# A change to a kernel

A Trainium2 kernel in raw Bass for eight cores. Each change is traced through the code before it is run; then its result is given, and at the end why.

## The inputs

From the reference program:

~~~python
D_MODEL = 1024
BATCH = 1
SEQ = 512
DEPTH = 1
DEC_BATCH = 8
DEC_SEQ = 4
PAST_LEN = 4096
PAGE_SIZE = 128
S5_WIDTH = D_MODEL // 2
S5_GROUP = 16
S5_GROUPS = S5_WIDTH // S5_GROUP
S5_STATE = 64
RET_HEADS = 4
RET_DK = D_MODEL // 8
RET_DV = D_MODEL // 8
RET_WIDTH = RET_HEADS * RET_DV
RET_CHUNK = 128
MIX_WIDTH = S5_WIDTH + RET_WIDTH
IN_WIDTH = S5_WIDTH + RET_HEADS * (2 * RET_DK + 2 * RET_DV)
IN_SPLITS = (S5_WIDTH,
             S5_WIDTH + RET_HEADS * RET_DK,
             S5_WIDTH + 2 * RET_HEADS * RET_DK,
             S5_WIDTH + 2 * RET_HEADS * RET_DK + RET_WIDTH)
D_FF = ((8 * D_MODEL // 3 + 255) // 256) * 256
N_MOD = 9
ROPE_BASE = 10000.0
EPS = 1e-6
kernel_name = 'hymba_s5_retnet_macaron_adaln_step'
~~~

The reference program's inputs, by name, type and shape, before any split over the cores:

~~~text
x_prompt: float32 [1, 512, 1024]
x_sample: float32 [8, 4, 1024]
state_ssm_re: float32 [1, 8, 32, 64]
state_ssm_im: float32 [1, 8, 32, 64]
state_ret: float32 [1, 8, 4, 128, 128]
c_prompt: float32 [1, 1024]
c_sample: float32 [8, 1024]
w_ada: float32 [1, 1024, 9216]
b_ada: float32 [1, 9216]
norm_ffn1: float32 [1, 1024]
ffn1_w_in: float32 [1, 1024, 5632]
ffn1_w_out: float32 [1, 2816, 1024]
norm_mix: float32 [1, 1024]
w_in_mix: float32 [1, 1024, 2560]
s5_lambda_re: float32 [1, 32, 64]
s5_lambda_im: float32 [1, 32, 64]
s5_log_dt: float32 [1, 32]
s5_b_re: float32 [1, 32, 64, 16]
s5_b_im: float32 [1, 32, 64, 16]
s5_c_re: float32 [1, 32, 16, 64]
s5_c_im: float32 [1, 32, 16, 64]
s5_d: float32 [1, 512]
s5_w_glu: float32 [1, 512, 1024]
w_out_mix: float32 [1, 1024, 1024]
norm_ffn2: float32 [1, 1024]
ffn2_w_in: float32 [1, 1024, 5632]
ffn2_w_out: float32 [1, 2816, 1024]
w_ada_final: float32 [1024, 2048]
b_ada_final: float32 [2048]
norm_final: float32 [1024]
~~~

## The kernel

This version passes the check below. Parts that the changes do not touch are left out, as marked.

~~~python
from contextlib import ExitStack
import numpy as np
import concourse.bass as bass
from concourse import mybir
F32, F32R = mybir.dt.float32, mybir.dt.float32r
ALU, ACT = mybir.AluOpType, mybir.ActivationFunctionType
AX = mybir.AxisListType
P = 128
CORES = 8
D_MODEL, SEQ, DEC_BATCH, NS, PAST_LEN = 1024, 512, 8, 4, 4096
D_FF = ((8 * D_MODEL // 3 + 255) // 256) * 256
EPS = 1e-6
TOK = 512
OS, GB = 80, 8
# ... lines 15 to 17 left out
HALF = TOK // 2
DT = D_MODEL // P
FT = D_FF // P
HT = FT // 2
HEADS, DK, DV, HD = 4, P, P, 64
CT, NT = 4, 16
NC_ = 2
SLOT = 2048
RAW, HI = 3, 2
BANKS = 6
MOD_TILES = 11 * DT
SH1, SC1, G1, SH2, SC2, G2, SH3, SC3, G3, SHF, SCF = range(0, MOD_TILES, DT)
HALVES = (1, 0)
UP, DOWN = [0, HT + DT], [HT, 2 * HT + DT]
PROJ = 2 * (HT + DT)
PU, PK, PQ, PV, PG = range(PROJ, PROJ + 10, 2)
GLU = PROJ + 10
# ... lines 35 to 41 stand in the diff
ADA_DVE = [m for m in range(MOD_TILES) if m not in ADA_PE]
ADA_CHUNKS = len(ADA_DVE) // 2
ADA_LAST = 1
# ... lines 45 to 49 left out
def layout(*parts):
    at, out = 0, {}
# ... lines 52 to 61 left out
def ada_share(j, i):
# ... lines 63 to 65 left out
    lo, hi = (4 * ADA_CHUNKS * sum(room[:m]) // sum(room) for m in (n, n + 1))
    mid = (lo + hi + 1) // 2 if i < HT else hi
    return range(lo, mid), range(mid, hi)
class Steps:
    def __init__(self, eng, sem):
        self.eng, self.sem, self.k = eng, sem, 0
    def mark(self, ins):
        ins.then_inc(self.sem, 1)
        self.k += 1
    def wait(self):
        self.eng.wait_ge(self.sem, self.k)
    def step(self, ins):
        self.mark(ins)
        self.wait()
def build(nc, a):
    with ExitStack() as ctx:
        def sb(name, shape, dt=F32):
            return ctx.enter_context(nc.sbuf_tensor(name, shape, dt))
        def sem(name):
            return ctx.enter_context(nc.semaphore(name))
        def overlay(parts):
            out = []
            with ExitStack() as life:
                for name, shape, dt in parts:
                    out.append(life.enter_context(nc.sbuf_tensor(name, shape, dt)))
            return out
        x = sb("x", [P, DT, TOK])
        x_g = sb("x_g", [P, DT, GB])
        h_g = sb("h_g", [P, DT, GB])
# ... lines 95 to 107 stand in the diff
        s5t = sb("s5t", [P, 8, NT])
        r48, r128 = sb("r48", [P, NT]), sb("r128", [P, NT])
        l48, l128, enter = sb("l48", [P, 2, NT]), sb("l128", [P, 2, NT]), sb("enter", [P, 2, 2, NT])
        h_in, v_in, c4, c8 = sb("h_in", [P, 2, NT]), sb("v_in", [P, 2, 2, NT]), sb("c4", [P, 4, NT]), sb("c8", [P, 4, 2, NT])
        ssm_out = sb("ssm_out", [P, 2, NT, 3])
        rms = sb("rms", [P, 4])
        eps_t, zero = sb("eps_t", [P, 1]), sb("zero", [P, 2])
        epsm = sb("epsm", [P, HEADS, 2])
# ... lines 116 to 138 stand in the diff
        h32 = [sb(f"h32_{s}", [P, TOK]) for s in range(2)]
        sb("z_end", [P, TOK])
        sq, ssq = tmp, h32[0]
        nt_ring = h32[1]
        ada_pe = overlay([(f"ada_pe{i}", [P, SLOT], F32) for i in range(4)]) + late_slots
        _, nt = overlay([("ada_pe_", [P, 2, SLOT], F32), ("nt", [P, DT, TOK], F32)])
        ut, kt, vt, u4, prod, rot = overlay([("ut", [P, 4, 512], F32), ("kt", [P, 4, 512], F32), ("vt", [P, 4, 512], F32),
                                             ("u4", [P, CT, 4, OS], F32), ("prod", [P, 4 * 4 * OS], F32), ("rot", [P, 3, NT // 2, OS], F32)])
# ... lines 147 to 167 stand in the diff
        tok = [acc[i // 2][:, i % 2] for i in range(4)]
        own_a, own_b = acc[2][:, 0], acc[2][:, 1]
        pn0, pn1 = pn[:, 0], pn[:, 1]
        key = [own_a, own_b, pn0, pn1]
# ... lines 172 to 177 left out
        def own4(ap):
            return ap[:, 0:HEADS * OS].rearrange("p (c n) -> p c n", c=HEADS)
        ident = prmv("ident")
# ... lines 181 to 187 stand in the diff
        hi_ready, lo_ready, hi_first, lo_first = (sem(n) for n in ("hi_ready", "lo_ready", "hi_first", "lo_first"))
        acc_ready, freed_act, freed_dve = sem("acc_ready"), sem("freed_act"), sem("freed_dve")
        hid_hi_ready, hid_lo_ready = sem("hid_hi_ready"), sem("hid_lo_ready")
        sq_ready, sq_used, ssq_ready, ms_ready, root_ready, factor_ready, spread_ready = (sem(n) for n in (
            "sq_ready", "sq_used", "ssq_ready", "ms_ready", "root_ready", "factor_ready", "spread_ready"))
        x_ready, half_acc_ready, x_half_ready, sq_half_ready, nt_ready, h_hi_ready, h_lo_ready, hs_ready, hs_hi_ready, hs_lo_ready, nf_ready = (sem(n) for n in (
            "x_ready", "half_acc_ready", "x_half_ready", "sq_half_ready", "nt_ready", "h_hi_ready", "h_lo_ready", "hs_ready", "hs_hi_ready", "hs_lo_ready", "nf_ready"))
        eps_ready, shift_ready, s5_exp, s5_angle, s5_trig, pow_ready, table_ready = (sem(n) for n in (
            "eps_ready", "shift_ready", "s5_exp", "s5_angle", "s5_trig", "pow_ready", "table_ready"))
        rpow_ready, lamp_ready, bb_ready, turned, turn_read, lc_ready = (sem(n) for n in (
            "rpow_ready", "lamp_ready", "bb_ready", "turned", "turn_read", "lc_ready"))
        tok_ready, half_done, own_ready, tok_read, kt_ready, v_ready = (sem(n) for n in (
            "tok_ready", "half_done", "own_ready", "tok_read", "kt_ready", "v_ready"))
        own_rows_ready, own_turned, uo_ready, u4_clear, bu_done, bu_read, m_done, m_read, scanned = (sem(n) for n in (
            "own_rows_ready", "own_turned", "uo_ready", "u4_clear", "bu_done", "bu_read", "m_done", "m_read", "scanned"))
        xo_ready, y_done, y_ready, gelu_ready, ssm_ready = (sem(n) for n in (
            "xo_ready", "y_done", "y_ready", "gelu_ready", "ssm_ready"))
        swapped, rope_done, qd_ready, g_ready = (sem(n) for n in ("swapped", "rope_done", "qd_ready", "g_ready"))
        kturn, ko_ready, s_done, s_ready, sc_done, scm_ready, o_done, mv_ready, hrstd_ready, on_ready, onturn, r_ready = (sem(n) for n in (
            "kturn", "ko_ready", "s_done", "s_ready", "sc_done", "scm_ready", "o_done", "mv_ready", "hrstd_ready", "on_ready", "onturn", "r_ready"))
# ... lines 208 to 230 stand in the diff
        def used(c):
            if c < PROJ:
                j, i = divmod(c, HT + DT)
                return acc_ready, UNITS * j + (2 * i + 2 if i < HT else 2 * HT + i - HT + 1)
            if c < GLU:
# ... lines 236 to 248 left out
        def ring(t, cols):
            at = HALF * (t % 2)
            return nt_ring[:, at + cols.start % HALF:at + HALF]
        def bank(n):
            return acc[n % BANKS // 2][:, n % 2]
        def half_bank(m, s):
            return bank(2 * UNITS - DT + m + 2 * s)
        def unit_freed(n):
            j, i = divmod(n, UNITS)
            if i < 2 * HT and i % 2 == 0:
                return freed_act, HT * j + i // 2 + 1
# ... lines 260 to 265 stand in the diff
            return slice(HALF * q, HALF * (q + 1))
        block = ctx.enter_context(nc.Block())
        @block.sync
        def _(sp):
            def load_ada(i):
                if i >= 2:
                    sp.wait_ge(ada_done, i - 1)
                sp.dma_start(ada[i % 2][:], a["ada"][i].rearrange("p (t k) -> p t k", t=2)).then_inc(ada_in[i % 2], 16)
            def load_ada_pe(i):
                sp.dma_start(ada_pe[i][:], a["ada_pe"][i]).then_inc(ada_pe_in[i], 16)
            def source(c):
# ... lines 277 to 279 left out
                for first, name in ((DOWN2, "down2"), (UP2, "up2"), (OUT, "out"), (GLU, "glu"), (PROJ, "proj")):
                    if c >= first:
                        return a[name][c - first]
            def load_chunk(c):
# ... lines 284 to 295 stand in the diff
                src = source(c)
                sp.dma_start(buffer(c)[:, 0:src.shape[1]], src).then_inc(arrived(c)[0], 16)
            sp.dma_start(prm[:], a["prm"]).then_inc(prm_in, 16)
            for i in range(4):
                load_ada_pe(i)
            sp.dma_start(x[:], a["x"].rearrange("p (t n) -> p t n", t=DT)).then_inc(x_in, 16)
            sp.dma_start(x_g[:], a["x_g"].rearrange("p (t n) -> p t n", t=DT)).then_inc(x_in, 16)
# ... lines 303 to 306 left out
            sp.dma_start(c_row[:], a["c"].rearrange("p (c k) -> p c k", c=NC_)).then_inc(c_in, 16)
            load_chunk(2)
            sp.dma_start(lc[:], a["s5_c"].rearrange("p (t r c) -> p t r c", t=NT, r=2)).then_inc(lc_in, 16)
            ada_next = 0
            def load_ada_until(products):
                nonlocal ada_next
                while ada_next < ADA_CHUNKS and 4 * (ada_next - 1) <= products:
# ... lines 314 to 320 stand in the diff
                load_ada_until(after.stop)
                if c == DOWN[0]:
                    sp.dma_start(cst[:], a["cst"]).then_inc(cst_in, 16)
# ... lines 324 to 336 stand in the diff
                sp.dma_start(a["y"][:, half * b:half * (b + 1)], y_out[:, 4 * b:4 * b + 4].rearrange("p t n -> p (t n)")).then_inc(stored, 16)
            sp.wait_ge(stored, 64)
        @block.gpsimd
        def _(pool):
# ... lines 341 to 376 left out
            pool.sem_inc(pow_ready, 1)
# ... lines 378 to 380 left out
            pool.sem_inc(table_ready, 1)
            def lo_half(t, s):
                pool.wait_ge(h_hi_ready, DT * (1 + s) + t + 1)
                cols = half_cols(HALVES[s])
                tt(hl[:, t, 1, cols], ring(t, cols), hl[:, t, 0, cols].bitcast(F32), ALU.subtract).then_inc(h_lo_ready, 1)
# ... lines 386 to 395 left out
        def _(act):
            st = Steps(act, act_step)
            fn = nc.scalar.activation
            def copy(out, in_, scale=1.0):
                return fn(out, in_, ACT.Copy, scale=scale)
            def split_hi(c):
# ... lines 402 to 406 left out
                at, n = 0, HT * P if c < PROJ and c % (HT + DT) >= HT else SLOT
                if c == PU + 1:
                    at = SLOT // 2
# ... lines 410 to 416 left out
            def square_half(m, s):
                act.wait_ge(x_half_ready, 2 * s + m - DT + 3)
                act.wait_ge(sq_used, DT + m - 1)
                cols = half_cols(HALVES[s])
# ... lines 421 to 433 left out
            def hi_half(t, s):
                act.wait_ge(nt_ready, DT * (1 + s) + t + 1)
                cols = half_cols(HALVES[s])
# ... lines 437 to 534 left out
            def mask_u(t):
                copy(ut[:, t], tok[t], scale=cstv("valid")[:, t:t + 1]).then_inc(tok_read, 1)
            act.wait_ge(tok_ready, 1)
            mask_u(2)
            mask_u(3)
            act.wait_ge(tok_ready, 2)
            copy(own_rows[0:OS], tok[0][0:OS]).then_inc(own_rows_ready, 1)
# ... lines 542 to 548 left out
            copy(u_o[:], own4(tok[3])).then_inc(uo_ready, 1)
            act.wait_ge(tok_ready, 3)
            for t in range(4):
                copy(kt[:, t], key[t]).then_inc(kt_ready, 1)
            def read_rotary(to, swapped_to, src):
                copy(to[:], own4(src))
                copy(swapped_to[0:HD], own4(src)[HD:P])
                copy(swapped_to[HD:P], own4(src)[0:HD]).then_inc(swapped, 1)
            split_hi(PV)
            act.wait_ge(own_turned, 2)
            read_rotary(k_o, swp_k, own_a)
            split_hi(PV + 1)
            act.wait_ge(own_ready, 1)
            read_rotary(q_o, swp, own_b)
            act.wait_ge(tok_ready, 4)
# ... lines 564 to 629 stand in the diff
            st = Steps(dve, dve_step)
            v = nc.vector
# ... lines 632 to 653 left out
            def sum_squares(j, m):
                dve.wait_ge(sq_ready, DT * j + m + 1)
                if m == 1:
                    tt(ssq[:], sq[0][:], sq[1][:], ALU.add).then_inc(sq_used, 2)
                elif m > 1:
                    dve.wait_ge(sq_used, DT * j + m)
                    tt(ssq[:], ssq[:], sq[m % 2][:], ALU.add).then_inc(sq_used, 1)
                if m == DT - 1:
                    dve.wait_ge(sq_used, DT * (j + 1))
                    dve.sem_inc(ssq_ready, 1)
            def residual_group(m, src):
                return stt(out=x_g[:, m], in0=src[:, 0:GB], scalar=mod[:, G1 + m, 1:2], in1=x_g[:, m], op0=ALU.mult, op1=ALU.add)
            def residual_half(m, s):
                n, q = 2 * UNITS - DT + m, HALVES[s]
                dve.wait_ge(*((half_acc_ready, m - DT + 3) if s == 0 else (acc_ready, n + 1)))
                cols = half_cols(q)
# ... lines 670 to 673 left out
                if s == 1:
                    dve.sem_inc(freed_dve, 1)
                dve.sem_inc(x_half_ready, 1)
            def sum_half(m, s):
                cols = token_half(HALVES[s])
# ... lines 679 to 693 left out
            def scale_half(t, s):
                cols = half_cols(HALVES[s])
# ... lines 696 to 964 left out
            st.wait()
            dve.sem_inc(scanned, 1)
            split_lo(PV + 1)
            for b in range(2):
# ... lines 969 to 976 left out
                dve.sem_inc(xo_ready, 1)
            st.mark(v.tensor_copy(ssm_out[:, :, :, 0:2], z[:, :, :, NS - 1:NS + GB:GB]))
            v.tensor_copy(ssm_out[:, :, :, 2], z[:, :, :, OS - 1]).then_inc(ssm_ready, 1)
# ... lines 980 to 1001 left out
            dve.sem_inc(rope_done, 1)
# ... lines 1003 to 1005 left out
            for w in range(2):
                tt(q_dec[w][:], q_o[:], dec[:, w], ALU.mult).then_inc(qd_ready, 1)
# ... lines 1008 to 1028 stand in the diff
            st.wait()
            for h in range(HEADS):
                ins = v.bn_aggr(mv[0:OS, h], stat[0:OS, h])
# ... lines 1032 to 1034 left out
            dve.wait_ge(hrstd_ready, 1)
            dve.wait_ge(mv_ready, 1)
            st.wait()
# ... lines 1038 to 1057 stand in the diff
                st.step(tt(s_new[:, w].rearrange("p (h v) -> p h v", h=HEADS), s0[:, w].rearrange("p (h v) -> p h v", h=HEADS), g, ALU.mult))
# ... lines 1059 to 1080 stand in the diff
                for first in range(0, DT, tiles):
                    t = slice(first, first + tiles)
# ... lines 1083 to 1119 stand in the diff
            mm = nc.tensor.matmul
            def mean_square(n, tiles):
                pe.wait_ge(ssq_ready, n)
                for c in tiles:
                    ins = mm(pn1[:, HALF + c:HALF + c + 1], ssq[:, P * c:P * (c + 1)], prmv("mean")[:, 0:1], start=True, stop=True)
# ... lines 1125 to 1212 left out
            for j in range(2):
# ... lines 1214 to 1219 left out
                for m in range(DT if j == 0 else DT - 2):
                    unit(UNITS * j + 2 * HT + m, DOWN[j] + m, HT, down_w, hid,
                         ready=(lambda t, j=j: pe.wait_ge(hid_lo_ready, HT * j + t + 1)) if m == 0 else None,
                         between=two(lam_turn, 2 * m - 4) if j and m >= 2 else None)
            def half_unit(m, s, between=None):
                n, c, cols = 2 * UNITS - DT + m, PROJ - DT + m, token_half(HALVES[s])
                to = half_bank(m, s)
# ... lines 1227 to 1253 left out
            def past_sums(ct):
# ... lines 1255 to 1257 left out
                for r in range(2):
                    for t in range(4):
                        tile, at = 4 * ct + t, 64 * (4 * r + t)
# ... lines 1261 to 1265 left out
            def token_passes(c, k):
# ... lines 1267 to 1273 left out
                cols = slice(512 * (k % 4), 512 * (k % 4) + 512)
# ... lines 1275 to 1326 left out
            def own_projection(first, bank):
                for m in range(4):
                    for k in range(DT):
# ... lines 1330 to 1332 left out
                        for g in range(2):
                            at = 512 * (k % 4) + P * m + 64 * g
# ... lines 1335 to 1354 left out
            ins.then_inc(y_done, 1)
# ... lines 1356 to 1372 left out
            for i, to in enumerate((own_a, own_b)):
                pe.wait_ge(*arrived(GLU + i))
                w = buffer(GLU + i)
                for m in range(4):
                    for k in range(4):
                        for g in range(2):
                            at = 512 * k + P * m + 64 * g
                            ins = mm(to[64 * g:64 * (g + 1), OS * m:OS * (m + 1)], w[:, at:at + 64], y_o[:, k], start=(k == 0), stop=(k == 3))
                ins.then_inc(late_done, 1)
# ... lines 1382 to 1389 left out
            ins.then_inc(o_done, 1)
# ... lines 1391 to 1396 left out
            ins.then_inc(snew_done, 1)
            own_projection(PG, tok[1])
            pe.wait_ge(on_ready, 1)
            for h in range(HEADS):
# ... lines 1401 to 1483 stand in the diff
    if core == CORES - 1:
        return start, np.arange(OS), []
    prompt = np.arange(GB, OS) if core else np.arange(0)
    return start, prompt, [(0, core + 1 if core else 1)] + ([(GB, 0)] if core == 0 else [])
def constants(core):
# ... lines 1489 to 1492 left out
    last = core == CORES - 1
# ... lines 1494 to 1509 left out
    for at, _ in sampled:
# ... lines 1511 to 1518 left out
    for at, n, w in runs:
        step, cols = np.arange(n), slice(at, at + n)
# ... lines 1521 to 1535 left out
def kernel(**inputs):
# ... lines 1537 to 1539 left out
    one = {n: t[0] if t.shape[0] == 1 and n not in ("x_prompt", "c_prompt") else t for n, t in v.items()}
    both = {}
# ... lines 1542 to 1554 stand in the diff
        t[:, :, ADA_PE].reshape(2, 4, P, ADA_BLOCKS, 512).transpose(3, 0, 2, 1, 4)).reshape(-1, P, SLOT)
    both["ada"] = np.ascontiguousarray(t[:, :, ADA_DVE].reshape(DT * P, -1, 2, P).transpose(1, 3, 2, 0)).reshape(-1, P, SLOT)
# ... lines 1557 to 1580 left out
    for core in range(CORES):
# ... lines 1582 to 1586 left out
        for at, b in sampled:
# ... lines 1588 to 1598 left out
        for at, b in sampled:
# ... lines 1600 to 1613 left out
    for core, o in enumerate(out):
        start, prompt, sampled = roles(core)
        y = o["y"].reshape(P, DT, OS).transpose(2, 1, 0).reshape(OS, D_MODEL)
        ssm = o["ssm"].reshape(P, 2, NT, 3).transpose(1, 3, 2, 0).reshape(2, 3, 32, 64)
        ret = o["ret"].reshape(DK, 2, HEADS, DV).transpose(1, 2, 0, 3)
        y_prompt[0, start:start + len(prompt)] = y[prompt]
        for at, b in sampled:
# ... lines 1621 to 1625 left out
~~~

## The check

Each version is built for the chip and then run in the instruction-level simulator with its race detector on. The run must end, and the outputs must be finite and agree with the reference within bounds. A version can fail by a data race, a semaphore race, a deadlock, NaN or inf, wrong values, a read of memory that it has not written, or a refusal by the build. The simulator fills memory that was never written with NaN and refuses most reads of bytes that still belong to an earlier tile.

## Change 1, to the kernel above

~~~diff
--- before.py
+++ after.py
@@ -35,7 +35,8 @@
 OUT = GLU + 2
 UP2 = OUT + 4
 DOWN2 = UP2 + FT
-CHUNKS = DOWN2 + HT
+CHUNKS = DOWN2 + 2 * DT
+GROUPS = ((0, 4), (4, 6), (6, 8))
 UNITS = 2 * HT + DT
 ADA_PE = list(range(SC1, SC1 + DT)) + list(range(SH1, SH1 + DT))
 ADA_BLOCKS = len(ADA_PE) // 4
@@ -95,13 +96,13 @@
         cst = sb("cst", [P, CST_N])
         wlo = overlay([(f"wlo{s}", [P, SLOT], F32R) for s in range(RAW)])
         raw = [sb(f"raw{s}", [P, SLOT]) for s in range(RAW)]
+        hi_slots = overlay([(f"hi_slot{s}", [P, SLOT], F32) for s in range(HI)])
         whi = [sb(f"whi{s}", [P, SLOT], F32R) for s in range(HI)]
         mod = sb("mod", [P, MOD_TILES, NC_])
         prm = sb("prm", [P, PRM_N])
-        hid_o, = overlay([("hid_o", [P, FT, 2, OS], F32R)])
+        hid_o, = overlay([("hid_o", [P, FT, OS], F32)])
         et = sb("et", [P, 2, NT, P])
         late_eighth, = overlay([("late_eighth", [P, SLOT], F32)])
-        late_eighth_lo, = overlay([("late_eighth_lo", [P, SLOT], F32R)])
         lb = sb("lb", [P, CT, 2, P])
         lc = sb("lc", [P, NT, 2, 32])
         s5r, s5lam, s5beta, s5pow = sb("s5r", [P, NT]), sb("s5lam", [P, 2, NT]), sb("s5beta", [P, 2, NT]), sb("s5pow", [P, 2, 8, NT])
@@ -116,23 +117,22 @@
         stat, mv, hrstd = sb("stat", [P, HEADS, 6]), sb("mv", [P, HEADS, 2]), sb("hrstd", [P, HEADS, 1])
         b_raw, = overlay([("b_raw", [P, 2, NT, 16], F32)])
         nf = sb("nf", [P, DT, OS])
+        own_slot, = overlay([("own_slot", [P, SLOT], F32)])
         whi_u, = overlay([("whi_u", [P, SLOT], F32R)])
         r_pow, lam_p = overlay([("r_pow", [P, 2, 4, P], F32), ("lam_p", [P, 2, 4, P], F32)])
         u_o, k_o, q_o, swp, q_dec0, q_dec1 = (sb(n, [P, HEADS, OS]) for n in ("u_o", "k_o", "q_o", "swp", "q_dec0", "q_dec1"))
         q_dec, swp_k = (q_dec0, q_dec1), q_dec0
         own_rows = sb("own_rows", [P, 512])
         late_slots = overlay([(f"late{s}", [P, SLOT], F32) for s in range(4)])
-        late_lo = overlay([(f"late_lo{s}", [P, SLOT], F32R) for s in range(4)])
-        whi_out3 = late_lo[3]
         hl = sb("hl", [P, DT, 2, TOK], F32R)
         lam_t, = overlay([("lam_t", [P, 2, NT, P], F32)])
         more_slots = overlay([(f"more{s}", [P, SLOT], F32) for s in range(2)])
         more_lo = overlay([(f"more_lo{s}", [P, SLOT], F32R) for s in range(2)])
         ada = [sb(f"ada{s}", [P, 2, D_MODEL]) for s in range(2)]
         bb, bbc = overlay([("bb", [P, 2, NT, 32], F32), ("bbc", [P, CT, 3, 4, 16], F32)])
-        whi_c, = overlay([("whi_c", [P, SLOT], F32R)])
+        c_slot, = overlay([("c_slot", [P, SLOT], F32)])
         c_row = sb("c_row", [P, NC_, D_MODEL])
-        nf_hl, nt_o, y_out = overlay([("nf_hl", [P, DT, 2, OS], F32R), ("nt_o", [P, DT, OS], F32), ("y_out", [P, DT, OS], F32)])
+        nt_o, y_out = overlay([("nt_o", [P, DT, OS], F32), ("y_out", [P, DT, OS], F32)])
         z, = overlay([("z", [P, 2, NT, OS], F32)])
         _, b4 = overlay([("sq_", [P, 3, TOK], F32), ("b4", [P, 4, NT, 16], F32)])
         tmp = [sb(f"tmp{s}", [P, TOK]) for s in range(2)]
@@ -147,21 +147,18 @@
         _, red = overlay([("red_at", [P, 8704 + 3 * NT // 2 * OS], F32), ("red", [P, CT, 4, 4, 4], F32)])
         _, kr_tmp = overlay([("rot_at", [P, 8704], F32), ("kr_tmp", [P, 4, HEADS, HD], F32)])
         s0, s_new = overlay([("s0", [P, 2, HEADS * DV], F32), ("s_new", [P, 2, HEADS * DV], F32)])
-        _, res_rows, sig_, rstd_o = overlay([("ut_", [P, 4, 512], F32), ("res_rows", [P, D_MODEL], F32), ("sig", [P, CT, OS], F32), ("rstd_o", [P, OS], F32)])
+        _, sl0, sl1, sig, rstd_o = overlay([("ut_", [P, 4, 512], F32), ("sl0", [P, 2, OS], F32), ("sl1", [P, 2, OS], F32), ("sig", [P, CT, OS], F32),
+                                            ("rstd_o", [P, OS], F32)])
+        sl = (sl0, sl1)
         _, a_tab = overlay([("kt_", [P, 8, 512], F32), ("a_tab", [P, NT, OS], F32)])
-        _, whi_v = overlay([("kt_2", [P, 8, 512], F32), ("whi_v", [P, SLOT], F32R)])
-        _, ko0, ko1, scm, y_o, g_o, on, _, mix_hl, mix, gs = overlay(
+        _, v_slot = overlay([("kt_2", [P, 8, 512], F32), ("v_slot", [P, SLOT], F32)])
+        _, ko0, ko1, scm, y_o, g_o, on, _, mix, gs = overlay(
             [("vt_", [P, 12, 512], F32), ("ko0", [P, HEADS, DK], F32), ("ko1", [P, HEADS, DK], F32), ("scm", [P, HEADS, OS], F32),
              ("y_o", [P, CT, OS], F32), ("g_o", [P, HEADS, OS], F32), ("on", [P, HEADS, DV], F32), ("gap", [P, 64], F32),
-             ("mix_hl", [P, DT, 2, OS], F32R), ("mix", [P, DT, OS], F32), ("gs", [P, DT, OS], F32)])
+             ("mix", [P, DT, OS], F32), ("gs", [P, DT, OS], F32)])
         ko = (ko0, ko1)
         hid = sb("hid", [P, HT, 2, TOK], F32R)
-        whi_late = [whi_c, whi[1], whi[0], whi_v]
-        whi_out = whi_late[0:3] + [whi_out3]
         fam = et[:].rearrange("p r t n -> p (r t n)")
-        sig = sig_
-        sl = [res_rows[:, 2 * P * s:2 * P * (s + 1)] for s in range(2)]
-        ht = [res_rows[:, 2 * P * s:2 * P * (s + 1)] for s in range(2, 4)]
         mod_rows = fam[0:NC_, 0:P * len(ADA_PE)]
         acc = [ctx.enter_context(nc.psum_tensor(f"acc{s}", [P, 2, 512], F32)) for s in range(3)]
         pn = ctx.enter_context(nc.psum_tensor("pn", [P, 2, 512], F32))
@@ -181,7 +178,7 @@
         lam = prmv("lam").rearrange("p (a t) -> p a t", a=3)
         xo = x[:, :, 0:OS]
         prm_in, c_in, x_in, lc_in, cst_in, bb_in, s0_in = (sem(n) for n in ("prm_in", "c_in", "x_in", "lc_in", "cst_in", "bb_in", "s0_in"))
-        raw_in = [sem(f"raw_in{s}") for s in range(10)]
+        raw_in = [sem(f"raw_in{s}") for s in range(15)]
         ada_in, ada_pe_in = [sem(f"ada_in{s}") for s in range(2)], [sem(f"ada_pe_in{i}") for i in range(2 * ADA_BLOCKS)]
         ada_done, c_ready, cs_ready, mod_rows_done, mod_rows_ready, mod_rows_act, mod_pe_ready = (sem(n) for n in (
             "ada_done", "c_ready", "cs_ready", "mod_rows_done", "mod_rows_ready", "mod_rows_act", "mod_pe_ready"))
@@ -208,23 +205,19 @@
         snew_done, snew_ready = sem("snew_done"), sem("snew_ready")
         late_done, sig_ready, glu_ready, xo_sum_ready, xo_sq_ready, ms2_ready, root2_ready, nf2_ready = (sem(n) for n in (
             "late_done", "sig_ready", "glu_ready", "xo_sum_ready", "xo_sq_ready", "ms2_ready", "root2_ready", "nf2_ready"))
-        silu2_ready, ht_ready, ht_turned, hid2_ready, rows_ready, rows_turned = (sem(n) for n in (
-            "silu2_ready", "ht_ready", "ht_turned", "hid2_ready", "rows_ready", "rows_turned"))
-        rows_done, half2_done = sem("rows_done"), sem("half2_done")
-        out_hi, out_lo = sem("out_hi"), sem("out_lo")
-        hi2_ready, lo2_ready, hid2_hi = (sem(n) for n in ("hi2_ready", "lo2_ready", "hid2_hi"))
+        silu2_ready, hid2_ready, out_done = (sem(n) for n in ("silu2_ready", "hid2_ready", "out_done"))
         y_out_ready, stored = sem("y_out_ready"), sem("stored")
         act_step, dve_step, pool_step = sem("act_step"), sem("dve_step"), sem("pool_step")
-        mid_places = (2, 0, 1, 2, 0, 1, 8, 9, 2, 0) + (1, 8) + (9, 3, 4, 5)
-        late_places = (7, 1, 8, 2, 0, 9, 3, 4, 5, 6)
+        mid_places = (2, 0, 1, 2, 0, 1, 8, 9, 2, 12) + (0, 1) + (8, 11, 9, 10)
+        late_places = (3, 4, 5, 6, 7, 0, 1, 14, 2, 12, 13, 8, 11, 9, 10)
         def place(c):
             if c < PROJ:
                 return c % RAW
             return mid_places[c - PROJ] if c < UP2 else late_places[(c - UP2) % len(late_places)]
         def buffer(c):
-            return (raw + late_slots + [late_eighth] + more_slots)[place(c)]
+            return (raw + late_slots + [late_eighth] + more_slots + hi_slots + [c_slot, v_slot, own_slot])[place(c)]
         def low(c):
-            return (wlo + late_lo + [late_eighth_lo] + more_lo)[place(c)]
+            return {0: wlo[0], 1: wlo[1], 2: wlo[2], 8: more_lo[0], 9: more_lo[1]}[place(c)]
         def arrived(c):
             before = sum(1 for b in range(c) if place(b) == place(c))
             return raw_in[place(c)], 16 * before + 16
@@ -260,6 +253,8 @@
             return freed_dve, (HT + DT) * j + (i // 2 if i < 2 * HT else HT + i - 2 * HT) + 1
         def ffn2_bank(i):
             return (own_a, own_b, pn0, pn1)[i % 4]
+        def hidden(i, s):
+            return ffn2_bank(i)[:, 2 * OS * s:2 * OS * (s + 1)].rearrange("p (f n) -> p f n", f=2)
         def bu_banks(ct):
             return (tok[2], tok[3]) if ct < CT - 1 else (tok[0], tok[1])
         def token_half(q):
@@ -284,12 +279,9 @@
                 same = [b for b in range(c) if place(b) == place(c)]
                 if same:
                     sp.wait_ge(*used(same[-1]))
-                elif place(c) == 7:
-                    sp.wait_ge(y_done, 1)
-                elif place(c) >= 8:
-                    sp.wait_ge(m_done, CT)
-                elif place(c) == 6:
-                    sp.wait_ge(late_done, UP2 - GLU)
+                elif place(c) >= 7:
+                    sp.wait_ge(*{7: (y_done, 1), 8: (m_done, CT), 9: (m_done, CT), 10: (tok_ready, 4), 11: (half_done, 3),
+                                 12: (m_read, CT), 13: (snew_done, 1), 14: (o_done, 1)}[place(c)])
                 elif place(c) >= RAW:
                     sp.wait_ge(tok_ready, 4)
                     sp.wait_ge(nf_ready, 1)
@@ -314,7 +306,13 @@
                     load_ada(ada_next)
                     ada_next += 1
             load_ada_until(0)
-            for c in range(RAW, OUT + 1):
+            for c in range(RAW, CHUNKS):
+                if c == UP2 + 4:
+                    sp.wait_ge(ssm_ready, 1)
+                    sp.dma_start(a["ssm"], ssm_out[:].rearrange("p r t w -> p (r t w)")).then_inc(stored, 16)
+                if c == DOWN2:
+                    sp.wait_ge(snew_ready, 1)
+                    sp.dma_start(a["ret"], s_new[:].rearrange("p w n -> p (w n)")).then_inc(stored, 16)
                 before, after = ada_share(*divmod(c - RAW, HT + DT)) if c - RAW < PROJ else (range(0), range(0))
                 load_ada_until(before.stop)
                 load_chunk(c)
@@ -324,13 +322,6 @@
                     sp.dma_start(b_raw[:], a["s5_b"].rearrange("p (r t c) -> p r t c", r=2, t=NT)).then_inc(bb_in, 16)
                 if c == PV + 1:
                     sp.dma_start(s0[:], a["s0"].rearrange("p (w n) -> p w n", w=2)).then_inc(s0_in, 16)
-            sp.wait_ge(ssm_ready, 1)
-            sp.dma_start(a["ssm"], ssm_out[:].rearrange("p r t w -> p (r t w)")).then_inc(stored, 16)
-            for c in range(OUT + 1, CHUNKS):
-                if c == UP2 + 6:
-                    sp.wait_ge(snew_ready, 1)
-                    sp.dma_start(a["ret"], s_new[:].rearrange("p w n -> p (w n)")).then_inc(stored, 16)
-                load_chunk(c)
             for b in range(2):
                 sp.wait_ge(y_out_ready, b + 1)
                 half = DT // 2 * OS
@@ -564,66 +555,30 @@
             act.wait_ge(scanned, 1)
             for t in range(4):
                 copy(vt[:, t], tok[t]).then_inc(v_ready, 1)
-            def split_out(i):
-                act.wait_ge(*arrived(OUT + i))
-                act.wait_ge(*((m_read, CT), (half_done, 3), (tok_ready, 4), (nf_ready, 1))[i])
-                copy(whi_out[i][:], buffer(OUT + i)[:]).then_inc(out_hi, 1)
             act.wait_ge(y_ready, 1)
             fn(y_o[:], y_o[:], ACT.Gelu_apprx_tanh).then_inc(gelu_ready, 1)
-            split_out(0)
-            split_out(1)
             act.wait_ge(late_done, 1)
             act.wait_ge(s_done, 1)
             fn(sig[:], own4(own_a), ACT.Sigmoid).then_inc(sig_ready, 1)
-            split_out(2)
-            split_out(3)
             act.wait_ge(own_ready, 2)
             fn(g_o[:], own4(tok[1]), ACT.Silu).then_inc(g_ready, 1)
-            def split_late(n):
-                if n >= CHUNKS - UP2:
-                    return
-                act.wait_ge(*arrived(UP2 + n))
-                if n == 3:
-                    act.wait_ge(snew_done, 1)
-                else:
-                    act.wait_ge(late_done, (UP2 + n - 4 if n >= 4 else OUT + n) + 1 - GLU)
-                copy(whi_late[n % 4][:], buffer(UP2 + n)[:]).then_inc(hi2_ready, 1)
-            for n in range(2):
-                split_late(n)
-            def read_rows(j, end):
-                for b in range(2):
-                    act.wait_ge(*((late_done, end - GLU) if b else (rows_done, j + 1)))
-                    copy(res_rows[0:OS, 512 * b:512 * (b + 1)], tok[b][0:OS]).then_inc(rows_ready, 1)
-                    if b == 0:
-                        fn(rms[:, 0:1], eps_t[:], ACT.Sqrt)
+            def have_table(of):
+                fn(rms[:, 0:1], eps_t[:], of)
             def own_root(j):
-                for b in range(2):
-                    act.wait_ge(xo_sum_ready, 2 * j + b + 1)
-                    t = slice(4 * b, 4 * b + 4)
-                    fn(nt_o[:, t], xo[:, t], ACT.Square).then_inc(xo_sq_ready, 1)
+                for n, (lo, hi) in enumerate(GROUPS):
+                    act.wait_ge(xo_sum_ready, len(GROUPS) * j + n + 1)
+                    fn(nt_o[:, lo:hi], xo[:, lo:hi], ACT.Square).then_inc(xo_sq_ready, 1)
                 act.wait_ge(ms2_ready, j + 1)
                 fn(pn0[:, 0:OS], pn0[:, 0:OS], ACT.Sqrt, bias=eps_t[:]).then_inc(root2_ready, 1)
-            read_rows(0, UP2)
+            have_table(ACT.Sqrt)
             own_root(0)
-            split_late(2)
-            split_late(3)
-            def read_hidden(i):
-                act.wait_ge(ht_turned, i + 1)
-                copy(hid_o[:, 2 * i:2 * i + 2, 0], tok[2 + i % 2][:, 0:2 * OS].rearrange("p (f n) -> p f n", f=2)).then_inc(hid2_hi, 1)
+            have_table(ACT.Silu)
             for i in range(HT):
-                split_late(2 * i + 4)
                 act.wait_ge(late_done, UP2 + 2 * i + 2 - GLU)
                 if i >= 2:
-                    act.wait_ge(ht_ready, i - 1)
-                fn(sl[i % 2][0:OS], ffn2_bank(i)[0:OS, 0:2 * P], ACT.Silu).then_inc(silu2_ready, 1)
-                split_late(2 * i + 5)
-                if i:
-                    read_hidden(i - 1)
-            read_hidden(HT - 1)
-            for i in range(HT):
-                split_late(FT + i + 4)
-            act.wait_ge(ht_turned, HT)
-            read_rows(1, CHUNKS)
+                    act.wait_ge(hid2_ready, i - 1)
+                fn(sl[i % 2][:], hidden(i, 0), ACT.Silu).then_inc(silu2_ready, 1)
+            have_table(ACT.Sqrt)
             own_root(1)
         @block.vector
         def _(dve):
@@ -1008,21 +963,33 @@
             dve.wait_ge(y_done, 1)
             st.step(tt(y_o[:], u_o[:], prmv("skip").unsqueeze(2).broadcast_to([P, CT, OS]), ALU.mult))
             tt(y_o[:], y_o[:], own4(pn1), ALU.add).then_inc(y_ready, 1)
-            def split_out(i):
-                dve.wait_ge(out_hi, i + 1)
-                tt(low(OUT + i)[:], buffer(OUT + i)[:], whi_out[i][:].bitcast(F32), ALU.subtract).then_inc(out_lo, 1)
+            parts = ((1, slice(0, GB)), (0, slice(GB, OS)))
+            def residual(g, banks, groups, done, last=True):
+                for (lo, hi), ready in zip(groups, done):
+                    dve.wait_ge(*ready)
+                    t = slice(lo, hi)
+                    sums = own4(banks[lo // 4])[:, lo % 4:lo % 4 + hi - lo]
+                    for c, cols in parts:
+                        factors = mod[:, g + lo:g + hi, c:c + 1].broadcast_to([P, hi - lo, cols.stop - cols.start])
+                        st.mark(tt(gs[:, t, cols], sums[:, :, cols], factors, ALU.mult))
+                    st.wait()
+                    ins = tt(xo[:, t], xo[:, t], gs[:, t], ALU.add)
+                    if last:
+                        ins.then_inc(xo_sum_ready, 1)
+                    else:
+                        st.mark(ins)
+                if not last:
+                    st.wait()
             dve.wait_ge(kturn, 1)
             for w in range(2):
                 kdec = cstv("kdec")[0:OS, HEADS * w:HEADS * (w + 1)].unsqueeze(2).broadcast_to([OS, HEADS, DK])
                 tt(ko[w][0:OS], tok[0][0:OS].rearrange("p (h d) -> p h d", h=HEADS), kdec, ALU.mult).then_inc(ko_ready, 1)
-            split_out(0)
             dve.wait_ge(s_done, 1)
             dve.wait_ge(s0_in, 16)
             tt(s0[:, 0], s0[:, 0], tok[2], ALU.add).then_inc(s_ready, 1)
             dve.wait_ge(sc_done, 1)
             tt(scm[0:OS], tok[1][0:OS, 0:HEADS * OS].rearrange("p (h n) -> p h n", h=HEADS),
                cstv("smask")[0:OS].rearrange("p (h n) -> p h n", h=HEADS), ALU.mult).then_inc(scm_ready, 1)
-            split_out(1)
             dve.wait_ge(o_done, 1)
             for h in range(HEADS):
                 st.mark(v.bn_stats(stat[0:OS, h], tok[3][0:OS, DV * h:DV * (h + 1)]))
@@ -1038,20 +1005,13 @@
             for h in range(HEADS):
                 ins = v.tensor_scalar(on[0:OS, h], tok[3][0:OS, DV * h:DV * (h + 1)], mv[0:OS, h, 0:1], hrstd[0:OS, h], ALU.subtract, ALU.mult)
             ins.then_inc(on_ready, 1)
-            split_out(2)
             dve.wait_ge(sig_ready, 1)
             dve.wait_ge(late_done, 2)
-            def split_mix(t):
-                st.step(v.tensor_copy(mix_hl[:, t, 0], mix[:, t]))
-                return tt(mix_hl[:, t, 1], mix[:, t], mix_hl[:, t, 0].bitcast(F32), ALU.subtract)
-            for t in (slice(0, 2), slice(2, CT)):
-                st.step(tt(mix[:, t], sig[:, t], own4(own_b)[:, t], ALU.mult))
-                split_mix(t).then_inc(glu_ready, 1)
-            split_out(3)
+            tt(mix[:, 0:CT], sig[:], own4(own_b), ALU.mult).then_inc(glu_ready, 1)
             dve.wait_ge(onturn, 1)
             dve.wait_ge(g_ready, 1)
-            st.step(tt(mix[:, CT:DT], g_o[:], own4(tok[2]), ALU.mult))
-            split_mix(slice(CT, DT)).then_inc(r_ready, 1)
+            tt(mix[:, CT:DT], g_o[:], own4(tok[2]), ALU.mult).then_inc(r_ready, 1)
+            residual(G2, (own_a, own_b), ((0, 4), (4, 8)), [(late_done, OUT + b + 1 - GLU) for b in range(2)], last=False)
             dve.wait_ge(snew_done, 1)
             for w in range(2):
                 g = cstv("g_out")[:, HEADS * w:HEADS * (w + 1)].unsqueeze(2).broadcast_to([P, HEADS, DV])
@@ -1059,22 +1019,13 @@
                 st.mark(tt(s_new[:, w], s_new[:, w], pn[:, w], ALU.add))
             st.wait()
             dve.sem_inc(snew_ready, 1)
-            parts = ((1, slice(0, GB)), (0, slice(GB, OS)))
             def modulated(out, in_, at, t, op):
                 for c, cols in parts:
                     factors = mod[:, at + t.start:at + t.stop, c:c + 1].broadcast_to([P, t.stop - t.start, cols.stop - cols.start])
                     st.mark(tt(out[:, t, cols], in_[:, t, cols], factors, op))
                 st.wait()
-            def residual(j, g, banks):
-                for b in range(2):
-                    dve.wait_ge(rows_turned, 2 * j + b + 1)
-                    t = slice(4 * b, 4 * b + 4)
-                    for c, cols in parts:
-                        st.mark(tt(gs[:, t, cols], own4(banks[b])[:, :, cols], mod[:, g + 4 * b:g + 4 * b + 4, c:c + 1].broadcast_to([P, 4, cols.stop - cols.start]), ALU.mult))
-                    st.wait()
-                    tt(xo[:, t], xo[:, t], gs[:, t], ALU.add).then_inc(xo_sum_ready, 1)
             def own_norm(j, sc, sh, out, tiles, finish):
-                dve.wait_ge(xo_sum_ready, 2 * j + 2)
+                dve.wait_ge(xo_sum_ready, len(GROUPS) * (j + 1))
                 modulated(gs, xo, sc, slice(0, DT), ALU.mult)
                 dve.wait_ge(root2_ready, j + 1)
                 st.step(v.reciprocal(rstd_o[:], pn0[:, 0:OS]))
@@ -1083,37 +1034,12 @@
                     st.step(tt(gs[:, t], gs[:, t], rstd_o[:].unsqueeze(1).broadcast_to([P, tiles, OS]), ALU.mult))
                     modulated(out, gs, sh, t, ALU.add)
                     finish(t)
-            def split_late(n):
-                if n < CHUNKS - UP2:
-                    dve.wait_ge(hi2_ready, n + 1)
-                    c = UP2 + n
-                    tt(low(c)[:], buffer(c)[:], whi_late[n % 4][:].bitcast(F32), ALU.subtract).then_inc(lo2_ready, 1)
-            for n in range(2):
-                split_late(n)
-            residual(0, G2, (own_a, own_b))
-            def split_normed(t):
-                st.step(v.tensor_copy(nf_hl[:, t, 0], nf[:, t]))
-                tt(nf_hl[:, t, 1], nf[:, t], nf_hl[:, t, 0].bitcast(F32), ALU.subtract).then_inc(nf2_ready, 1)
-            own_norm(0, SC3, SH3, nf, 2, split_normed)
-            split_late(2)
-            split_late(3)
-            def split_hidden(i):
-                dve.wait_ge(hid2_hi, i + 1)
-                tt(hid_o[:, 2 * i:2 * i + 2, 1], tok[2 + i % 2][:, 0:2 * OS].rearrange("p (f n) -> p f n", f=2),
-                   hid_o[:, 2 * i:2 * i + 2, 0].bitcast(F32), ALU.subtract).then_inc(hid2_ready, 1)
+            residual(G2, (tok[0], tok[1]), GROUPS, ((late_done, OUT + 3 - GLU), (out_done, 1), (late_done, OUT + 4 - GLU)))
+            own_norm(0, SC3, SH3, nf, 2, lambda t: dve.sem_inc(nf2_ready, 1))
             for i in range(HT):
-                split_late(2 * i + 4)
                 dve.wait_ge(silu2_ready, i + 1)
-                if i >= 2:
-                    dve.wait_ge(ht_turned, i - 1)
-                tt(ht[i % 2][0:OS], sl[i % 2][0:OS], ffn2_bank(i)[0:OS, 2 * P:4 * P], ALU.mult).then_inc(ht_ready, 1)
-                split_late(2 * i + 5)
-                if i:
-                    split_hidden(i - 1)
-            split_hidden(HT - 1)
-            for i in range(HT):
-                split_late(FT + i + 4)
-            residual(1, G3, (own_a, own_b))
+                tt(hid_o[:, 2 * i:2 * i + 2], sl[i % 2][:], hidden(i, 1), ALU.mult).then_inc(hid2_ready, 1)
+            residual(G3, (tok[0], tok[1]), GROUPS, [(late_done, DOWN2 + 2 * hi - GLU) for _, hi in GROUPS])
             own_norm(1, SCF, SHF, y_out, 4, lambda t: dve.sem_inc(y_out_ready, 1))
         @block.tensor
         def _(pe):
@@ -1401,83 +1327,50 @@
                 ins = nc.tensor.transpose(tok[2][:, OS * h:OS * (h + 1)], on[0:OS, h], ident[0:OS, 0:OS])
             ins.then_inc(onturn, 1)
             pe.wait_ge(g_ready, 1)
-            def out_half(i, b):
-                pe.wait_ge(*((glu_ready, i + 1) if i < CT // 2 else (r_ready, 1)))
-                pe.wait_ge(out_hi, i + 1)
-                pe.wait_ge(out_lo, i + 1)
-                for s in range(2):
-                    at = D_MODEL * s + 512 * b
-                    for n, (part, w) in enumerate(((0, whi_out[i]), (1, whi_out[i]), (0, low(OUT + i)))):
-                        ins = mm(tok[b][0:OS], mix_hl[:, 2 * i + s, part], w[:, at:at + 512],
-                                 start=(i == 0 and s == 0 and n == 0), stop=(i == 3 and s == 1 and n == 2))
-                if b == 0 and i == 3:
-                    ins.then_inc(rows_done, 1)
-                if b == 1:
-                    ins.then_inc(late_done, 1)
-            def turn_rows(n, b):
-                pe.wait_ge(rows_ready, 2 * n + b + 1)
-                for m in range(4 * b, 4 * b + 4):
-                    ins = nc.tensor.transpose((own_a, own_b)[b][:, OS * (m % 4):OS * (m % 4 + 1)], res_rows[0:OS, P * m:P * (m + 1)],
-                                              ident[0:OS, 0:OS])
-                ins.then_inc(rows_turned, 1)
+            def own_block(to, m, w, at, x_in, start, stop):
+                for g in range(2):
+                    ins = mm(to[64 * g:64 * (g + 1), OS * m:OS * (m + 1)], w[:, at + 64 * g:at + 64 * (g + 1)], x_in, start=start, stop=stop)
+                return ins
+            def out_chunk(n):
+                h, b = divmod(n, 2)
+                pe.wait_ge(*((r_ready, 1) if h else (glu_ready, 1)))
+                pe.wait_ge(*arrived(OUT + n))
+                for m in range(4):
+                    for k in range(4):
+                        ins = own_block(((own_a, own_b), (tok[0], tok[1]))[h][b], m, buffer(OUT + n), 512 * k + P * m, mix[:, 4 * h + k],
+                                        start=(k == 0), stop=(k == 3))
+                    if (h, b, m) == (1, 1, 1):
+                        ins.then_inc(out_done, 1)
+                ins.then_inc(late_done, 1)
             def own_mean(j):
-                for b in range(2):
-                    pe.wait_ge(xo_sq_ready, 2 * j + b + 1)
-                    for t in range(4 * b, 4 * b + 4):
+                for n, (lo, hi) in enumerate(GROUPS):
+                    pe.wait_ge(xo_sq_ready, len(GROUPS) * j + n + 1)
+                    for t in range(lo, hi):
                         ins = mm(pn0[:, 0:OS], prmv("mean"), nt_o[:, t], start=(t == 0), stop=(t == DT - 1))
                 ins.then_inc(ms2_ready, 1)
-            for i in range(2):
-                for b in range(2):
-                    out_half(i, b)
-            out_half(2, 0)
-            out_half(3, 0)
-            out_half(2, 1)
-            turn_rows(0, 0)
-            out_half(3, 1)
-            turn_rows(0, 1)
+            for n in range(4):
+                out_chunk(n)
             own_mean(0)
-            def turn_hidden(i):
-                pe.wait_ge(ht_ready, i + 1)
-                if i >= 2:
-                    pe.wait_ge(hid2_ready, i - 1)
+            for f in range(FT):
+                i, at = divmod(f, 2)
+                if i >= 4 and at == 0:
+                    pe.wait_ge(hid2_ready, i - 3)
+                pe.wait_ge(*arrived(UP2 + f))
                 for s in range(2):
-                    ins = nc.tensor.transpose(tok[2 + i % 2][:, OS * s:OS * (s + 1)], ht[i % 2][0:OS, P * s:P * (s + 1)], ident[0:OS, 0:OS])
-                ins.then_inc(ht_turned, 1)
-            def late_chunk(n, parts, done, ready=None):
-                c = UP2 + n
-                pe.wait_ge(hi2_ready, n + 1)
-                for k, (to, x_hl, at, first, _) in enumerate(parts):
-                    if ready:
-                        ready(k)
-                    for part in range(2):
-                        mm(to[0:OS], x_hl[:, part], whi_late[n % 4][:, at:at + 512], start=first and part == 0, stop=False)
-                pe.wait_ge(lo2_ready, n + 1)
-                for to, x_hl, at, _, last in parts:
-                    ins = mm(to[0:OS], x_hl[:, 0], low(c)[:, at:at + 512], start=False, stop=last)
-                ins.then_inc(done, 1)
-            for i in range(HT):
-                if i >= 4:
-                    pe.wait_ge(ht_ready, i - 3)
-                for n in (2 * i, 2 * i + 1):
-                    tiles_ready = (lambda k, n=n: pe.wait_ge(nf2_ready, 2 * n + k // 2 + 1)) if i == 0 else None
-                    late_chunk(n, [(ffn2_bank(i), nf_hl[:, 4 * (n % 2) + k], 512 * k, n % 2 == 0 and k == 0, n % 2 == 1 and k == 3) for k in range(4)],
-                               late_done, ready=tiles_ready)
-                if i:
-                    turn_hidden(i - 1)
-            def rows_of(i, b):
-                return [(tok[b], hid_o[:, 2 * i + s], D_MODEL * s + 512 * b, i == 0 and s == 0, i == HT - 1 and s == 1) for s in range(2)]
-            for i in range(HT - 2):
-                pe.wait_ge(hid2_ready, i + 1)
-                late_chunk(FT + i, rows_of(i, 0) + rows_of(i, 1), late_done)
-                if i == 0:
-                    turn_hidden(HT - 1)
-            pe.wait_ge(hid2_ready, HT)
-            late_chunk(FT + HT - 2, rows_of(HT - 2, 0), half2_done)
-            late_chunk(FT + HT - 1, rows_of(HT - 1, 0), rows_done)
-            late_chunk(FT + HT - 2, rows_of(HT - 2, 1), late_done)
-            turn_rows(1, 0)
-            late_chunk(FT + HT - 1, rows_of(HT - 1, 1), late_done)
-            turn_rows(1, 1)
+                    for k in range(DT):
+                        if f == 0 and s == 0 and k % 2 == 0:
+                            pe.wait_ge(nf2_ready, k // 2 + 1)
+                        ins = own_block(ffn2_bank(i), 2 * s + at, buffer(UP2 + f), P * (DT * s + k), nf[:, k], start=(k == 0), stop=(k == DT - 1))
+                ins.then_inc(late_done, 1)
+            for m in range(DT):
+                for j in range(2):
+                    c = DOWN2 + 2 * m + j
+                    pe.wait_ge(*arrived(c))
+                    if m == 0:
+                        pe.wait_ge(hid2_ready, HT if j else HT // 2 + 1)
+                    for t in range(HT):
+                        ins = own_block(tok[m // 4], m % 4, buffer(c), P * t, hid_o[:, HT * j + t], start=(j == 0 and t == 0), stop=(j == 1 and t == HT - 1))
+                    ins.then_inc(late_done, 1)
             own_mean(1)
 def roles(core):
     start = 72 * (core - 1) if core else 0
@@ -1542,13 +1435,13 @@
     def tiled(w, split, order, shape):
         return np.ascontiguousarray(w.reshape(split).transpose(order)).reshape(shape)
     both["up1"] = tiled(one["ffn1_w_in"], (DT, P, 2, FT, P), (3, 1, 2, 0, 4), (FT, P, SLOT))
-    both["up2"] = tiled(one["ffn2_w_in"], (2, 4, P, 2, HT, 2 * P), (4, 0, 2, 1, 3, 5), (FT, P, SLOT))
+    both["up2"] = tiled(one["ffn2_w_in"], (DT, P, 2, FT, P), (3, 1, 2, 0, 4), (FT, P, SLOT))
     both["down1"] = tiled(one["ffn1_w_out"], (2, HT, P, DT, P), (0, 3, 2, 1, 4), (2 * DT, P, HT * P))
-    both["down2"] = tiled(one["ffn2_w_out"], (HT, 2, P, D_MODEL), (0, 2, 1, 3), (HT, P, SLOT))
+    both["down2"] = tiled(one["ffn2_w_out"], (2, HT, P, DT, P), (3, 0, 2, 1, 4), (2 * DT, P, HT * P))
     w = tiled(one["w_in_mix"], (2, 4, P, 5, 512), (3, 0, 2, 1, 4), (5, 2, P, SLOT))
     both["proj"] = np.ascontiguousarray(w[[0, 2, 1, 3, 4]]).reshape(10, P, SLOT)
     both["glu"] = np.ascontiguousarray(tiled(one["s5_w_glu"], (4, P, 2, 512), (2, 1, 0, 3), (2, P, SLOT))[::-1])
-    both["out"] = tiled(one["w_out_mix"], (4, 2, P, D_MODEL), (0, 2, 1, 3), (4, P, SLOT))
+    both["out"] = tiled(one["w_out_mix"], (2, 4, P, 2, 512), (0, 3, 2, 1, 4), (4, P, SLOT))
     wa = np.concatenate([one["w_ada"], v["w_ada_final"]], 1)
     t = wa.reshape(DT, P, MOD_TILES, P)
     both["ada_pe"] = np.ascontiguousarray(
~~~

### Trace

1. Hunks in order.
 - Constants: `CHUNKS = DOWN2 + 2 * DT`; new `GROUPS`.
 - SBUF: new `hi_slots`, `own_slot`, `c_slot`, `v_slot`; `hid_o`, `mix`, `sl0/sl1` become plain F32; the hi/lo late buffers go.
 - Semaphores: `raw_in` grows to 15; 13 names go and `silu2_ready, hid2_ready, out_done` come.
 - `mid_places`, `late_places`, `buffer`, `low`, and `hidden` (a view of a PSUM bank) change.
 - SP: first-use waits for places 7 to 14, and one load loop.
 - ACT: splits and row reads go; `have_table`, `own_root` over three groups, and Silu from `hidden` come.
 - DVE: `residual` reads PSUM by group; splits go.
 - PE: `own_block`, `out_chunk`, direct FFN2 and down loops.
 - Host: `up2`, `down2`, `out` are retiled.

2. Do the host layouts match the indices? `out` is (h, b, p, k, 512) with chunk 2h+b, and the code reads `512 * k + P * m` with `mix[:, 4 * h + k]`. `up2` is (f, p, s, k, 128), read at `P * (DT * s + k)`. `down2` is (m, j, p, t, 128), HT = 11, so 1408 columns, read at `P * t` as chunk `DOWN2 + 2 * m + j`. All three match.

3. Are the accumulation groups sound? In `out_chunk(0)`, m=0 runs k=0..3 to its end before m=1 starts. In FFN2, f=0 finishes region 0, then region 2; f=1 finishes 1 and 3. In the down loop, m=3 accumulates j=0 and j=1 in one region before m=4. A `start` clears flag bits only, and no other group is open in the bank on the quadrants it writes then. The sums are split over `own_a`+`tok[0]` and `own_b`+`tok[1]`, and both residual calls add them. This is correct.

4. Do the aliases in SBUF hold?
 - `own_slot` covers 8192 bytes: six tiles of 1280 bytes (7680) and 512 bytes of `own_rows`. Its load waits `o_done`, after the scores and outputs that read q, k and `q_dec`. `u_o` was read before `y_ready`.
 - `late_eighth` covers `lb` and `lc` (4096 each) and waits `y_done`.
 - `v_slot` lies at byte 16384, on `vt`, and waits `snew_done`, as the removed `whi_v` did.
 - `c_slot` lies on `c_row` and waits `m_read, CT`, as `whi_c` did.
 - Hi slots 10 and 11 wait `tok_ready, 4` and `half_done, 3`, the waits `split_out` used for `whi[0]` and `whi[1]`.
 - `sl0` starts at byte 8192, and `s_new` ends at 8192, so the `ret` store is undisturbed.
 - `mix` starts at 24576+4096+3840+2048+256 = 34816, where `mix_hl` stood.
 - `nt_o` moves to the start of `z`. Its Square follows `xo_sum_ready`, after the DVE `ssm_out` copies of `z`.
 No clobber shows in the printed lines.

5. Can the loads deadlock? PROJ+9 takes place 12, GLU takes 0 and 1, OUT takes 8, 11, 9, 10. UP2+0..3 take 3..6, UP2+4 takes 7, UP2+5 takes 0 and waits for GLU's use, UP2+7 takes 14 (`o_done`), UP2+10 takes 13 (`snew_done`), UP2+11 takes 8, whose last reader is OUT+0. Each awaited event needs only chunks already loaded. The stores wait `ssm_ready` at UP2+4 and `snew_ready` at DOWN2, both produced before the FFN2 work. `low` lacks place 12, but PG+1 feeds the F32 `own_projection`. The body of `used` for late chunks is left out; its late count is taken as `late_done`. No cycle shows.

6. FFN2 hand-off. At i=0, PE fills `own_a` and `late_done` reaches UP2+2-GLU; ACT reads columns 0..159, then `silu2_ready` lets DVE read 160..319. At i=4, PE waits `hid2_ready` 1 before rewriting `own_a`. At i=10 it waits 7, freeing bank 2 from i=6. ACT reuses `sl[i % 2]` after `hid2_ready` i-1. Down j=0 waits 6, i.e. 12 hidden tiles for the 11 read; j=1 waits 11. Banks of different i differ, so no engine meets another here.

7. DVE chain. Within `residual`, `st.wait()` stands between the products and the add, and the `last=False` call ends in a wait before the second call rewrites `gs`. `own_norm` waits `xo_sum_ready` 3, then 6. ACT waits 1, 2, 3 and 4, 5, 6. The PE wait on `xo_sq_ready` has the same counts. These are ordered.

8. Semaphore total: 5 more in `raw_in`, 13 names removed and 3 kept or new, so the number falls by 5.

9. Now the reads of `tok[1]` by group. The first call that publishes groups uses `((late_done, OUT + 3 - GLU), (out_done, 1), (late_done, OUT + 4 - GLU))`. In PE, `if (h, b, m) == (1, 1, 1): ins.then_inc(out_done, 1)` fires with m=2 and m=3 still to run. DVE then reads `own4(banks[1])[:, 0:2]`, columns 0..159 of `tok[1]`. PE continues at once with `own_block(tok[1], 2, ...)`, columns 160..239. `tok[1]` is `acc[0][:, 1]`, 512 fp32 = 2048 bytes = one bank. Is there any wait by PE between m=1 and m=2? None: both waits stand before the m loop.

10. The columns are disjoint; does that help? The Trainium skill's PSUM page says that a TensorE write against a VectorE read on one bank and quadrant collides even at disjoint columns, and that guarding must be by bank. All four quadrants are involved, since both g halves are written. DVE's first group waits only for `tok[0]`, which is finished half a chunk earlier, so DVE can be ready at `out_done`. Sixteen small matmuls remain in the bank.

11. The second residual repeats it. Group (4,6) waits `late_done, DOWN2 + 12 - GLU`, reached after m=5. PE goes on with m=6 and m=7 in `tok[1]`, 2·2·11·2 = 88 matmuls, held only by chunk arrival, while DVE reads columns 0..159. The group (0,4) read is of `tok[0]` alone, against writes in `tok[1]`, and is clean. The removed code had turned each half in its own bank (`own_a`, `own_b`).

12. Weighing: the data flow, layouts, aliases and counts hold. The unordered PE write and DVE read in the one bank `tok[1]` comes up first after `out_done`, and again in the down projection. Whether it is reported depends on the check treating same-bank use as a conflict, which its list includes. The forecast is a PSUM bank conflict at the group (4, 6) read.

Verdict before the run: it fails with a data race (chance of passing: 36 in 100).

### Result

The version failed with a data race.

~~~text
PsumBankConflict: PSUM bank conflict (core 0): DVE READ(acc0) and the earlier PE WRITE(acc0) both use PSUM bank 1, partitions 0-31, and nothing orders them: the earlier instruction is PE instruction #2521 and engine DVE is only synchronized with PE instructions through #2506.
Prior Instruction I-5482 :  PE Matmult out=[dt.float32@acc0_set+752:[[1024, 64], [1, 80]]] in=[dt.float32@mix_set+560:[[640, 128], [1, 80]], dt.float32@hi_slot0_set+1920:[[2048, 128], [1, 64]]] start_tensor_calc=False stop_tensor_calc=True tile_size=(128, 64) tile_position=(0, 0) 
Current Instruction I-2465 : DVE TensorTensor wait:S[out_done]>=1 out=[dt.float32@gs_set+320:[[640, 128], [80, 2], [1, 8]]] in=[dt.float32@acc0_set+512:[[1024, 128], [80, 2], [1, 8]], dt.float32@mod_set+89:[[176, 128], [2, 2], [0, 8]]] op=AluOpType.mult  update:S[dve_step]++1
~~~

## Trying a fix

Step 9 found this fault and step 11 its repeat: the message's PE Matmult at `acc0_set+752`, which is 512 + 240 and so m=3 of `tok[1]`, meets the DVE read at `acc0_set+512` that waited only `out_done`. Tiles 6 and 7 need a bank of their own in both projections; `tok[2]` is free after `r_ready`.

~~~diff
--- before.py
+++ after.py
@@ -966,8 +966,8 @@
             parts = ((1, slice(0, GB)), (0, slice(GB, OS)))
             def residual(g, banks, groups, done, last=True):
-                for (lo, hi), ready in zip(groups, done):
+                for (lo, hi), bank_, ready in zip(groups, banks, done):
                     dve.wait_ge(*ready)
                     t = slice(lo, hi)
-                    sums = own4(banks[lo // 4])[:, lo % 4:lo % 4 + hi - lo]
+                    sums = own4(bank_)[:, lo % 4:lo % 4 + hi - lo]
                     for c, cols in parts:
                         factors = mod[:, g + lo:g + hi, c:c + 1].broadcast_to([P, hi - lo, cols.stop - cols.start])
@@ -1035,10 +1035,10 @@
                     modulated(out, gs, sh, t, ALU.add)
                     finish(t)
-            residual(G2, (tok[0], tok[1]), GROUPS, ((late_done, OUT + 3 - GLU), (out_done, 1), (late_done, OUT + 4 - GLU)))
+            residual(G2, tok[0:3], GROUPS, ((late_done, OUT + 3 - GLU), (out_done, 1), (late_done, OUT + 4 - GLU)))
             own_norm(0, SC3, SH3, nf, 2, lambda t: dve.sem_inc(nf2_ready, 1))
             for i in range(HT):
                 dve.wait_ge(silu2_ready, i + 1)
                 tt(hid_o[:, 2 * i:2 * i + 2], sl[i % 2][:], hidden(i, 1), ALU.mult).then_inc(hid2_ready, 1)
-            residual(G3, (tok[0], tok[1]), GROUPS, [(late_done, DOWN2 + 2 * hi - GLU) for _, hi in GROUPS])
+            residual(G3, tok[0:3], GROUPS, [(late_done, DOWN2 + 2 * hi - GLU) for _, hi in GROUPS])
             own_norm(1, SCF, SHF, y_out, 4, lambda t: dve.sem_inc(y_out_ready, 1))
         @block.tensor
@@ -1338,5 +1338,5 @@
                 for m in range(4):
                     for k in range(4):
-                        ins = own_block(((own_a, own_b), (tok[0], tok[1]))[h][b], m, buffer(OUT + n), 512 * k + P * m, mix[:, 4 * h + k],
+                        ins = own_block(tok[b + (4 * b + m) // 6] if h else (own_a, own_b)[b], m, buffer(OUT + n), 512 * k + P * m, mix[:, 4 * h + k],
                                         start=(k == 0), stop=(k == 3))
                     if (h, b, m) == (1, 1, 1):
@@ -1370,5 +1370,5 @@
                         pe.wait_ge(hid2_ready, HT if j else HT // 2 + 1)
                     for t in range(HT):
-                        ins = own_block(tok[m // 4], m % 4, buffer(c), P * t, hid_o[:, HT * j + t], start=(j == 0 and t == 0), stop=(j == 1 and t == HT - 1))
+                        ins = own_block(tok[m // 4 + m // 6], m % 4, buffer(c), P * t, hid_o[:, HT * j + t], start=(j == 0 and t == 0), stop=(j == 1 and t == HT - 1))
                     ins.then_inc(late_done, 1)
             own_mean(1)
~~~

Each of the three groups now has its own bank, so PE writes `tok[2]` while DVE reads `tok[1]`, and the column offsets stay as they were. The earlier DVE read of `tok[2]` for `mix` precedes `r_ready`, on which PE waits; its reuse in the down projection follows `nf2_ready`. No semaphore, count or space is added. The risk left is a later fault that the first one hid, in the aliases or the left-out lines. Chance of passing: 83 in 100.

The patched version passed the check.

The run bears out the cause and ends clean; the patched version was not run on a chip. The patch cures the fault: the PE writes that follow each early signal fall in another bank. It gives up no overlap and no part of the change, only room in `tok[2]`. "Tiles 6 and 7 need a bank of their own" is too strong, since a later wait would do too. The down-projection hunk was not tested alone.

## Why change 1 failed

A signal that lets VectorE read a PSUM bank must follow TensorE's earlier writes to that bank and quadrant, and TensorE's later writes must wait for the read or go to another bank or quadrant. The rule is from the Trainium skill's PSUM page. Before the change, each `rows_turned` count came after the last transpose into its own bank. A chip would be harmed if the accesses overlap in time: the page measures a collision error and wrong data. Whether they overlap is not run here.

The trace in hindsight. The forecast was right, by the real cause. Steps 9 and 10 decided it, and their counts hold, as do those of step 11.

False: step 1, where `mix` and `sl0/sl1` "become plain F32". `mix` was F32 before, and the old `sl` were slices of the F32 `res_rows`; only `hid_o` changes from F32R to F32, while `mix_hl` is removed. Step 8 holds: `raw_in` gains 15 − 10 = 5, the removed lines declare 13 names, and the added lines declare 3 (`silu2_ready` and `hid2_ready` again, and the new `out_done`), so the total falls by 13 − 3 − 5 = 5.

In step 6, "Banks of different i differ" is false as written: `ffn2_bank(i)` repeats every four, so i=0 and i=4 share `own_a`, and the wait on `hid2_ready` that the step names keeps that reuse safe. Step 5 rested on the unprinted body of `used`. Step 12 says that the check's list includes same-bank use, but the list names only a data race; the result settles the doubt, since the bank conflict is reported as one. The second overlap, in step 11, was never reported by itself; the patched version removes it too, with `tok[m // 4 + m // 6]`.

To carry over. When a change lets VectorE read part of a PSUM bank on an early signal, check whether TensorE still writes any column of that bank and quadrant after the signal without waiting for the read, however disjoint the columns.
